# A change to a kernel

A Trainium2 kernel in raw Bass. Each change is traced through the code before it is run; then its result is given, and at the end why.

## The inputs

From the reference program:

~~~python
D_MODEL = 2048
BATCH = 1
SEQ = 256
DEPTH = 1
CHUNK = 64
D_MIX = D_MODEL
NORM_EPS = 1e-6
DSA_WIDTH = D_MIX // 2
DSA_HEAD_DIM = 128
DSA_HEADS = DSA_WIDTH // DSA_HEAD_DIM
IDX_HEADS = 16
IDX_DIM = 64
TOPK_MAX = 256
ROPE_THETA = 10000.0
RWKV_WIDTH = D_MIX - DSA_WIDTH
RWKV_HEAD_DIM = 64
RWKV_HEADS = RWKV_WIDTH // RWKV_HEAD_DIM
DECAY_LORA = 64
AICL_LORA = 64
GATE_LORA = 160
GN_EPS = 64e-5
N_GROUPS = 4
EXPERTS_PER_GROUP = 4
N_EXPERTS = N_GROUPS * EXPERTS_PER_GROUP
TOP_K_IN_GROUP = 2
D_EXPERT = 512
DSA_SPLITS = (DSA_WIDTH, DSA_WIDTH, DSA_WIDTH, IDX_HEADS * IDX_DIM, IDX_DIM, IDX_HEADS)
RWKV_SPLITS = (RWKV_WIDTH, DECAY_LORA, RWKV_WIDTH, RWKV_WIDTH, AICL_LORA, GATE_LORA)
DSA_COLS = sum(DSA_SPLITS)
RWKV_COLS = sum(RWKV_SPLITS)
IN_COLS = DSA_COLS + RWKV_COLS
A_HEADS = 8
A_EXPAND = 128
A_HEAD_V = 128
A_WIDTH = A_HEADS * A_EXPAND
A_CHUNK = 16
B_GROUPS = ((128, 1), (512, 4), (2048, 16))
B_HEADS_PER_GROUP = 4
B_HEAD_DIM = 64
C_WIDTH = 768
def setup_inputs(seed=0):
    out = dict(first_inputs(seed))
    for name, value in second_inputs(seed + 1).items():
        if name != "x":
            out[name + "_2"] = value
    return out
def setup_inputs(seed=0):
    import zlib
    import numpy as np
    out = dict(_drawn_inputs(seed))
    spreads = {}
    factors = {'q_gain': 7.277,
     'k_gain': 8.0,
     'k_k': 22.336,
     'k_a': 3.0,
     'ln_x_w': 6.824,
     'ln_x_b': 26.91,
     'b_route_group': 8.0,
     'b_route_expert': 29.315,
     'rel_bias_2': 49.662,
     'mix_norm_pre_2': 5.194,
     'mix_norm_post_2': 86.251,
     'b_gate_2': 37.926,
     'hgrn_norm_w_2': 53.989,
     'conv_b_2': 64.0,
     'conv_ln_g_2': 200.0,
     'conv_ln_b_2': 200.0,
     'mlp_norm_pre_2': 21.656,
     'mlp_norm_post_2': 88.651,
     'g_ffn': 4.797}
    for name, (base, spread) in spreads.items():
        noise = np.random.default_rng([zlib.crc32(name.encode()), seed]).standard_normal(out[name].shape)
        drawn = base * np.exp(spread * noise) if base else spread * noise
        out[name] = __import__('jax').numpy.asarray(drawn.astype(out[name].dtype))
    for name, factor in factors.items():
        out[name] = (out[name] * factor).astype(out[name].dtype)
    return out
~~~

## The kernel

This version passes the check below. Parts that the changes do not touch are left out, as marked.

~~~python
from contextlib import ExitStack
import numpy as np
import concourse.bass as bass
from concourse import mybir
F32 = mybir.dt.float32
F32R = mybir.dt.float32r
U32 = mybir.dt.uint32
ALU = mybir.AluOpType
ACT = mybir.ActivationFunctionType
AX = mybir.AxisListType
P = 128
D = 2048
S = 256
T = S // P
KT = D // P
RING = 8
FEW = 4
KC = 4
KT_HALF = KT // 2
NB = 512
HD, NH = 128, 8
IH, ID = 16, 64
AW = NH * HD
RH, RN = 16, 64
TOPK = 64
QCH = 64
# ... lines 27 to 33 left out
FE = 512
SLICES = 16
GH, GK = 8, 128
GW = GH * GK
BH, BD = 12, 64
# ... lines 39 to 41 left out
CT = CW // P
# ... lines 43 to 76 left out
def rotary(width):
    half = width // 2
    inv = np.float32(10000.0) ** (-np.arange(half, dtype=np.float32) * np.float32(2.0 / width))
    ang = (np.arange(S, dtype=np.float32)[:, None] * inv[None, :]).astype(np.float32)
    both = np.stack([np.cos(ang.astype(np.float64)), np.sin(ang.astype(np.float64))])
# ... lines 82 to 110 left out
class Steps:
    def __init__(self, engine, sem):
        self.engine, self.sem, self.n = engine, sem, 0
# ... lines 114 to 118 left out
class Ring:
    def __init__(self, nc, sem, buf):
        self.buf = buf
        self.full = [sem(f"slot{i}_full") for i in range(RING)]
        self.free = [sem(f"slot{i}_free") for i in range(RING)]
        self.loads, self.uses = [0] * RING, [0] * RING
# ... lines 125 to 127 left out
    def load(self, sp, slot, src, k, cols=NB, view=None, split_out=None):
        if split_out is None:
            sp.wait_ge(self.free[slot], k)
# ... lines 131 to 134 left out
    def first(self, sp, src, slots=RING, begin=0, view=None, split_out=lambda j: None):
# ... lines 136 to 139 left out
    def rest(self, sp, src, iters, body, split, slots=RING, beside=lambda i, j: None, at_last=lambda: None):
        per = body // slots
# ... lines 142 to 148 left out
        for j in range(slots, body):
            ap = src(iters - 1, j)
            self.load(sp, j % slots, ap, None, ap.shape[-1], None, split.out_of_ring(j - slots, iters - 1))
        for n in range(slots):
            self.loads[n] += iters * per - 1
    def done(self, engine, j, i, body, slots=RING):
        engine.wait_ge(self.free[j % slots], i * (body // slots) + (self.uses[j % slots] + j // slots + 2))
    def used(self, iters, body, slots=RING):
        for n in range(slots):
# ... lines 158 to 169 stand in the diff
        tt = slice(t * P, (t + 1) * P)
        return self.a[0][:, k, tt], self.a[1][:, k, tt]
    def begin_scalar(self, sc, cols=lambda j: NB):
        for q in range(4):
            ks = slice(q * KC, (q + 1) * KC)
            self.nc.scalar.copy(self.a[0][:, ks], self.act[:, ks]).then_inc(self.act_hi, 1)
            if q < 2:
                self.hi(sc, q, 0, cols(q))
    def begin_vector(self, ve, cols=lambda j: NB):
        for q in range(4):
            ks = slice(q * KC, (q + 1) * KC)
            ve.wait_ge(self.act_hi, q + 1)
            self.nc.vector.tensor_tensor(self.a[1][:, ks], self.act[:, ks], self.a[0][:, ks].bitcast(F32),
                                         ALU.subtract).then_inc(self.act_lo, 1)
            if q < 2:
                self.lo(ve, q, 0, cols(q))
    def begin_tensor(self, pe):
        pe.sem_inc(self.half_used, 2)
    def part_hi(self, q):
        ks = slice(q * KC, (q + 1) * KC)
        self.nc.scalar.copy(self.a[0][:, ks], self.act[:, ks]).then_inc(self.act_hi, 1)
    def part_lo(self, ve, q):
        ks = slice(q * KC, (q + 1) * KC)
        ve.wait_ge(self.act_hi, q + 1)
        self.nc.vector.tensor_tensor(self.a[1][:, ks], self.act[:, ks], self.a[0][:, ks].bitcast(F32),
                                     ALU.subtract).then_inc(self.act_lo, 1)
    def chunks(self, make, engine, i, first, last, cols=lambda j: NB):
        for j in range(first, last):
            make(engine, j, i, cols(j))
    def _half(self, j, half):
        return (j % 2) * 2 + half
    def _halves(self, j, half, i):
        return i * (2 * self.body) + (2 * j + half + 1)
    def done(self, engine, j, i=0):
        self.ring.done(engine, j, i, self.body, self.slots)
# ... lines 205 to 210 left out
    def hi_half(self, sc, j, half, i, cols=NB):
        ring, slot = self.ring, j % self.slots
        if half == 0:
            sc.wait_ge(ring.full[slot], i * (16 * (self.body // self.slots)) + 16 * (ring.uses[slot] + j // self.slots + 1))
            sc.wait_ge(self.half_used, i * self.body + (j + 1))
        else:
            self.done(sc, j - 2, i)
        ks = slice(half * self.HALF, (half + 1) * self.HALF)
        self.nc.scalar.copy(self.w[0][:, self._half(j, half), :, 0:cols],
                            self.view[:, slot, ks, 0:cols]).then_inc(self.hi_done, 1)
    def hi(self, sc, j, i, cols=NB):
        for half in range(2):
            self.hi_half(sc, j, half, i, cols)
    def lo_half(self, ve, j, half, i, cols=NB):
        ve.wait_ge(self.hi_done, self._halves(j, half, i))
        ks, q = slice(half * self.HALF, (half + 1) * self.HALF), self._half(j, half)
        self.nc.vector.tensor_tensor(self.w[1][:, q, :, 0:cols], self.view[:, j % self.slots, ks, 0:cols],
                                     self.w[0][:, q, :, 0:cols].bitcast(F32), ALU.subtract).then_inc(self.lo_done, 1)
    def lo(self, ve, j, i, cols=NB):
        for half in range(2):
            self.lo_half(ve, j, half, i, cols)
    def use_half(self, pe, j, half, out, parts, k0, first, last, cols=NB, tiles=T, i=0):
        pe.wait_ge(self.lo_done, self._halves(j, half, i))
        for k in range(self.HALF):
            kk = half * self.HALF + k
            w_hi, w_lo = (w[:, self._half(j, half), k, 0:cols] for w in self.w)
            for t in range(tiles):
                a_hi, a_lo = parts(k0 + kk, t)
                passes = [(a_hi, w_hi), (a_hi, w_lo)] + ([] if a_lo is None else [(a_lo, w_hi)])
                for n, (a, w) in enumerate(passes):
                    mm = self.nc.tensor.matmul(out(t), a, w, start=(first and k == n == 0),
                                               stop=(last and k == self.HALF - 1 and n == len(passes) - 1))
        mm.then_inc(self.half_used if half == 0 else self.ring.free[j % self.slots], 1)
    def use(self, pe, j, i, out, parts, k0, first, last, cols=NB, tiles=T):
        if not self.ready:
# ... lines 246 to 251 stand in the diff
    if isinstance(b, int):
        return view[b, c]
    return view[bass.ds(b, 1), c].rearrange("b p k n -> (b p) k n")
def inverse_root(nc, step, x, y, tmp, asked, rooted):
    step.engine.sem_inc(asked, 1)
# ... lines 257 to 265 left out
class Chip:
    def __init__(self, nc, ctx, dram):
        self.nc, self.dram = nc, dram
        self.psum = ctx.enter_context(nc.psum_tensor("psum", [P, 8, 512], F32))
        self.const = ctx.enter_context(nc.sbuf_tensor("const", [P, MAIN], F32))
        self.ring = Ring(nc, lambda n: ctx.enter_context(nc.semaphore(n)),
                         ctx.enter_context(nc.sbuf_tensor("ring", [P, RING, KC, NB], F32)))
        self.cols = ctx.enter_context(nc.sbuf_tensor("cols", [P, P], F32))
        self.warm = ctx.enter_context(nc.sbuf_tensor("warm", [P, 1], F32))
    def c(self, name):
        at, n = COL[name]
        return self.const[:, at:at + n]
    def warm_root(self):
        self.nc.scalar.activation(self.warm[:], self.c("ones")[:, 0:1], ACT.Sqrt)
class Stage:
    def __init__(self, chip, name):
        self.chip, self.name, self.ctx, self.sems = chip, name, ExitStack(), []
# ... lines 283 to 290 left out
    def sb(self, name, shape, dt=F32, align=32):
        return self.ctx.enter_context(self.chip.nc.sbuf_tensor(f"{self.name}_{name}", shape, dt, align_bytes=align))
    def sem(self, name):
        self.sems.append(self.chip.nc.alloc_semaphore(f"{self.name}_{name}"))
        return self.sems[-1]
    def steps(self, engine, name):
        return Steps(engine, self.sem(name))
class RawRows:
    BANKS = 5
    def __init__(self, chip, st, x, squares, sums, zero, split, gain):
        self.chip, self.x, self.squares, self.sums, self.zero, self.split, self.gain = chip, x, squares, sums, zero, split, gain
        self.rows = st.sb("raw_rows", [P, P])
        self.mean, self.rs, self.tmp = (st.sb(f"raw_{n}", [P, T]) for n in ("mean", "rs", "tmp"))
        (self.loaded, self.gain_in, self.rows_in, self.turned, self.copied, self.cleared, self.x_turned, self.summed,
         self.dve, self.asked, self.rooted, self.factored) = (st.sem(f"raw_{n}") for n in (
             "loaded", "gain_in", "rows_in", "turned", "copied", "cleared", "x_turned", "summed", "dve", "asked",
             "rooted", "factored"))
        self.x_in = [st.sem(f"raw_x_in{t}") for t in range(T)]
        self.par = chip.psum[:, 7, 0:NPAR]
        self.early = CC["g_mix"][1]
# ... lines 311 to 321 left out
        for name, (at, n) in CC.items():
# ... lines 323 to 328 left out
    def tensor(self, pe):
        nc, ident = self.chip.nc, self.chip.c("ident")
# ... lines 331 to 337 left out
    def turns(self, pe, first, end):
        nc, ident = self.chip.nc, self.chip.c("ident")
# ... lines 340 to 358 left out
    def part_lo(self, ve, q):
# ... lines 360 to 364 left out
        ins.then_inc(self.split.act_lo, 1)
# ... lines 366 to 371 left out
    def square(self, sc):
        for t in range(T):
            self.chip.nc.scalar.activation(self.squares[:, t], self.x[:, t], ACT.Square,
                                           accum_out=self.sums[:, t]).then_inc(self.summed, 1)
    def root(self):
        root(self.chip.nc, self.mean[:], self.rs[:], self.asked, self.rooted)
    def factors(self, ve):
# ... lines 379 to 383 left out
        ve.sem_inc(self.factored, 1)
CC = {}
_n = 0
for _k, _r in (("g_mix", KT), ("g_ffn", KT), ("mix_norm_pre_2", KT), ("mlp_norm_pre_2", KT), ("c_2", KT),
               ("conv_b_2", CT), ("conv_ln_g_2", CT), ("conv_ln_b_2", CT), ("hgrn_lb_logits_2", GH)):
    CC[_k] = (_n, _r)
# ... lines 390 to 403 stand in the diff
        nc, step = self.chip.nc, Steps(ve, self.dve)
        step(nc.vector.tensor_reduce(self.mean[:], self.sums, AX.X, ALU.add))
# ... lines 406 to 408 left out
        at = slice(q * NB, (q + 1) * NB)
        for t in range(T):
            ins = self.chip.nc.vector.tensor_scalar(self.y[:, t, at], self.x[:, t, at], self.rs[:, t:t + 1], None, ALU.mult)
            ins.then_inc(self.scaled, 1)
    def tensor(self, pe):
# ... lines 414 to 421 stand in the diff
        g = 2 * q
        sc.wait_ge(self.turned, g + 1)
        for k in (2 * g, 2 * g + 1):
            ins = self.chip.nc.scalar.activation(self.out[:, k], self.bank(g)[:, k % 2 * S:(k % 2 + 1) * S], ACT.Identity,
                                                 scale=self.gain[:, k:k + 1],
                                                 bias=0.0 if self.shift is None else self.shift[:, k:k + 1])
        ins.then_inc(self.left, 1)
    def leave_vector(self, ve, q):
# ... lines 430 to 435 left out
        ins.then_inc(self.left2, 1)
    def parts_hi(self, sc, split):
        self.leave_scalar(sc, 0)
        for q in range(KC):
# ... lines 440 to 442 left out
            sc.wait_ge(self.left2, q + 1)
# ... lines 444 to 453 left out
class Modulation:
    def __init__(self, chip, ctx):
        nc = chip.nc
        self.chip, self.used, self.loaded, self.left, self.start = chip, 0, 0, 0, 0
        self.row = ctx.enter_context(nc.sbuf_tensor("ada_row", [P, NB], F32))
        self.copied, self.stored = (ctx.enter_context(nc.semaphore(f"ada_{n}")) for n in ("copied", "stored"))
        at = CC["c_2"][0]
        self.c = lambda k: chip.cols[:, at + k:at + k + 1].broadcast_to([P, 32])
        self.bank = lambda part: chip.psum[:, 7]
# ... lines 463 to 474 left out
        part, half = divmod(group, 2)
# ... lines 476 to 488 left out
        nc, at = self.chip.nc, CC["c_2"][0]
# ... lines 490 to 525 left out
        ring = self.chip.ring
        self.loads, self.uses, self.start = list(ring.loads), list(ring.uses), self.loaded
        self.loaded += RING
    def end(self, upto):
        ring, n = self.chip.ring, (upto - self.start) // RING
        ring.loads, ring.uses = [x + n - 1 for x in self.loads], [x + n for x in self.uses]
# ... lines 532 to 535 left out
    def use(self, pe, n):
        ring, nc = self.chip.ring, self.chip.nc
        for j in range(self.used, self.used + n):
            part, k = divmod(j, KT)
            if k == 0 and part:
                pe.wait_ge(self.copied, part)
            pe.wait_ge(ring.full[j % RING], 16 * (self.uses[j % RING] + (j - self.start) // RING + 1))
            self.product(pe, j, ring.buf[:, j % RING]).then_inc(ring.free[j % RING], 1)
        self.used += n
# ... lines 545 to 550 left out
    def leave(self, sc):
        last = self.left * KT + KT - 1
# ... lines 553 to 565 left out
def rwkv(chip, mixT, x1, vt, bonus, ada):
    nc, d, bank = chip.nc, chip.dram, chip.psum
# ... lines 568 to 575 left out
    half = lambda i: slice(H * i, H * i + H)
    heads = lambda a: a.rearrange("p t (h c) -> p t h c", h=RH)
    with Stage(chip, "rw") as st:
        cur = st.sb("cur", [P, T, CUR])
        sig_w, rate = (st.sb(n, [P, T, AW]) for n in ("sig_w", "rate"))
        kk, gate = (x1[:, t].rearrange("p (t n) -> p t n", t=T) for t in range(T))
# ... lines 582 to 584 left out
        norm, stat, newton = (st.sb(n, [P, T, RH]) for n in ("norm", "stat", "newton"))
# ... lines 586 to 595 left out
        low = pool_[:, 10240:10240 + 4 * S].rearrange("p (j s) -> p j s", j=4)
# ... lines 597 to 623 left out
        at = lambda r0, a, n: d["proj1"][r0:r0 + S, DSA_COLS + a:DSA_COLS + a + n].rearrange("(t p) n -> p t n", p=P)
# ... lines 625 to 824 left out
                        mm = nc.tensor.transpose(bank[0:n, j, t * P:(t + 1) * P], cur[:, t, at_:at_ + n], chip.c("ident"))
# ... lines 826 to 1020 left out
ORDER_OUT = [(0, 0), (0, 1), (1, 0), (1, 1), (0, 2), (0, 3), (1, 2), (1, 3)] + [(b, c) for b in (2, 3) for c in range(KC)]
def mix_output(chip, mixT, x1, vt, bonus, ada, weights, next_weights):
    nc, d, ring, bank = chip.nc, chip.dram, chip.ring, chip.psum
    body, turns_at, spare = len(ORDER_OUT), 3, 8
# ... lines 1025 to 1027 left out
    sq, gate, v = tall(x1[:, 0]), tall(x1[:, 1]), tall(vt[:])
    pair = lambda b: slice((b % 2) * T, (b % 2) * T + T)
    last = lambda b: max(j for j, at in enumerate(ORDER_OUT) if at[0] == b)
# ... lines 1031 to 1033 left out
        split = Split(st, ring, mixT, body, slots=FEW)
        lnr = st.sb("lnr", [P, 2, AW])
        norm, stat, newton = (st.sb(n, [P, T, RH]) for n in ("norm", "stat", "newton"))
        x_in, left, rows_in, dve, centred, squared, asked, rooted, ready, turned, moved = (
            st.sem(n) for n in ("x_in", "left", "rows_in", "dve", "centred", "squared", "asked", "rooted", "ready",
                                "turned", "moved"))
# ... lines 1040 to 1157 left out
SLOTS = AT[3] + CAP[3]
PITCH, ALIGN = 280, 64
BOTH = 3
LOW = (0, SLOTS + CAP[3], SLOTS + CAP[3] + P, SLOTS)
class RouteInputs:
    def __init__(self, chip, st):
        self.d = chip.dram
        self.w, self.b = st.sb("w", [P, KT, NG + NE]), st.sb("b", [P, NG + NE])
        self.masks = st.sb("masks", [P, NCONST - RT0])
        self.w_in, self.b_in, self.masks_in = (st.sem(n) for n in ("w_in", "b_in", "masks_in"))
# ... lines 1168 to 1175 left out
    nc, bank = chip.nc, chip.psum
    with Stage(chip, name) as st:
        mean, scale, tmp = st.sb("mean", [P, T]), st.sb("scale", [P, T]), st.sb("tmp", [P, T])
        summed, dve, asked, rooted, scaled, turned, hi_made, lo_made = (
            st.sem(n) for n in ("summed", "dve", "asked", "rooted", "scaled", "turned", "hi_made", "lo_made"))
# ... lines 1181 to 1223 left out
class Routing:
    def __init__(self, ctx, nc):
        sb = lambda n, s, dt=F32, align=32: ctx.enter_context(nc.sbuf_tensor(f"rt_{n}", s, dt, align_bytes=align))
        self.order = sb("order", [P, NG], mybir.dt.int32)
        self.share, self.slot_share = sb("share", [P, T, EPG]), sb("slot_share", [P, NG, EPG])
        self.parts = [sb(f"a_{n}", [P, KT, S], F32R, ALIGN) for n in ("hi", "lo")]
        self.slot_parts = sb("s", [P, KT, T * PITCH], F32R)
# ... lines 1231 to 1234 left out
        at = group[ROUNDS[s][0]] * EPG + ROUNDS[s][1]
# ... lines 1236 to 1238 left out
    nc, d, bank = chip.nc, chip.dram, chip.psum
# ... lines 1240 to 1242 left out
        w_parts = [st.sb(f"w_{n}", [P, KT, N], F32R) for n in ("hi", "lo")]
# ... lines 1244 to 1252 left out
        ahead, orders = st.sb("ahead", [P, T, NG]), st.sb("orders", [P, NG])
        slots = st.sb("slots", [P, T, SLOTS], F32R)
        exact = slots[:].bitcast(F32)
        y_hi, y_lo = (st.sb(f"y_{n}", [P, T, D], F32R) for n in ("hi", "lo"))
# ... lines 1257 to 1434 left out
N_UP, PAIRED, LAST = 8, 8, len(ROUNDS) - 1
# ... lines 1436 to 1442 left out
    both = "U0 t U1 d0 U2 d1 U3 d2 d3 U4 u0 U5 u1 U6 u2 U7 u3 u4 T u5 D0 u6 D1 u7 D2 D3"
# ... lines 1444 to 1451 left out
CHUNKS, TURNS_AT = chunk_order()
def experts(chip, x1, rt, back, he, sums, ada, mod, modc, squares, source, next_weights):
    nc, ring, bank, d = chip.nc, chip.ring, chip.psum, chip.dram
    n_up, last, body = N_UP, LAST, len(CHUNKS)
    paired = lambda s: PAIRED < s < last
# ... lines 1457 to 1459 left out
    both = lambda s: rank(s) == BOTH
    wide = lambda s: T * rows(s) if both(s) else rows(s)
    half = CAP[BOTH]
    gate_bank, up_bank = (lambda s: 6 if both(s) and paired(s) else 0), (lambda s: 7 if both(s) and paired(s) else 2)
# ... lines 1464 to 1468 left out
    with Stage(chip, "moe") as st:
        split = Split(st, ring, None, body, ready=rt.parts, align=ALIGN)
        heT = [st.sb(f"heT_{n}", [P, KC, S], F32R, ALIGN) for n in ("hi", "lo")]
# ... lines 1472 to 1475 left out
        act_done, he_done, turned, heT_hi, heT_lo, added, placed, returned = (
            st.sem(n) for n in ("act_done", "he_done", "turned", "heT_hi", "heT_lo", "added", "placed", "returned"))
# ... lines 1478 to 1492 left out
        with nc.Block() as block:
# ... lines 1494 to 1503 left out
                def up(s, q, j):
                    to = (gate_bank, up_bank)[q // KC](s)
                    if q == 0 and s > PAIRED + 1 and rank(s) == 0:
                        pe.wait_ge(added, 4 * (s - 2) + 3)
                    if q == 0 and s == PAIRED + 2:
                        pe.wait_ge(returned, 4 * rank(PAIRED - 1))
                    split.use(pe, j, 0, lambda t: bank[0:wide(s), to + t], parts(s),
                              q % KC * KC, q % KC == 0, q % KC == KC - 1, tiles=tiles(s))
# ... lines 1512 to 1526 left out
                def turn_he(s):
                    n = rows(s)
                    if s:
                        pe.wait_ge(added, 4 * s if s > PAIRED else 4 * (s - 1) + tiles(s))
                    pe.wait_ge(he_done, s + 1)
                    for k in range(KC):
                        for t in range(tiles(s)):
                            at = (k % 2 * T + t if rank(s) == 0 else k) * P
                            mm = nc.tensor.transpose(bank[:, 4 + (k // 2 if rank(s) == 0 else 0), at:at + n],
                                                     he[0:n, t, k * P:(k + 1) * P], chip.c("ident")[0:n, 0:n])
                    mm.then_inc(turned, 1)
# ... lines 1538 to 1565 left out
            def _(sc):
                hi = lambda j0, first, end: split.chunks(split.hi, sc, 0, j0 + first, j0 + end)
                def f(s, j):
                    n = rows(s)
                    ring.done(sc, j, 0, body)
                    if both(s):
                        nc.scalar.copy(he[0:half, 1], bank[half:2 * half, gate_bank(s)]).then_inc(below, 1)
                        return
                    nc.scalar.activation(he[0:n, 0:tiles(s)], bank[0:n, 0:tiles(s)], ACT.Silu).then_inc(act_done, 1)
# ... lines 1575 to 1580 left out
                def turned_hi(s):
                    sc.wait_ge(turned, s + 1)
                    if rank(s) == 0:
                        for k in range(2):
                            ins = nc.scalar.copy(heT[0][:, 2 * k:2 * k + 2], flat(k))
                    else:
                        ins = nc.scalar.copy(heT[0][:, :, 0:rows(s)], one_tile[:, :, 0:rows(s)])
                    ins.then_inc(heT_hi, 1)
# ... lines 1589 to 1613 left out
            def _(ve):
                lo = lambda j0, first, end: split.chunks(split.lo, ve, 0, j0 + first, j0 + end)
# ... lines 1616 to 1635 left out
                def turned_lo(s):
                    ve.wait_ge(heT_hi, s + 1)
                    if rank(s) == 0:
                        for k in range(2):
                            ks = slice(2 * k, 2 * k + 2)
                            ins = nc.vector.tensor_tensor(heT[1][:, ks], flat(k), heT[0][:, ks].bitcast(F32), ALU.subtract)
                    else:
                        n = rows(s)
                        lower = heT[0][:, :, n:2 * n] if both(s) else heT[1][:, :, 0:n]
                        ins = nc.vector.tensor_tensor(lower, one_tile[:, :, 0:n], heT[0][:, :, 0:n].bitcast(F32),
                                                      ALU.subtract)
                    ins.then_inc(heT_lo, 1)
# ... lines 1648 to 1701 left out
def feed_forward(chip, act, out, weights, per, x, squares0, gain, shift, part, post):
    nc, ring, bank, d = chip.nc, chip.ring, chip.psum, chip.dram
# ... lines 1704 to 1706 left out
    n_up = 4
    one = n_up + KC
    body, last = one * per, SLICES - 1
# ... lines 1710 to 1733 stand in the diff
            st.sem(n) for n in ("rows_in", "dve", "squared", "asked", "rooted", "summed", "stored"))
        he_parts = lambda k, t: tuple(x[:, k, t * P:(t + 1) * P] for x in heT)
        final = at(rounds, left, 4, 1)
        def steps(engine, step):
            with engine.Fori(0, rounds) as i:
                for e in range(per):
# ... lines 1740 to 1742 left out
        with nc.Block() as block:
            @block.sync
            def _(sp):
# ... lines 1746 to 1752 left out
                def rows_late():
                    sp.wait_ge(split.act_lo, KT // KC)
                    sp.dma_start(bias, row(d["b_ada_2"][:, at_row])).then_inc(rows_in, 16)
                    sp.dma_start(weight[:], row(d[post])).then_inc(rows_in, 16)
                ring.rest(sp, weights, SLICES // per, body, split, FEW, beside, rows_late)
# ... lines 1758 to 1760 left out
                        sp.wait_ge(summed, 2 * t + n + 1)
                        sp.dma_start(to[t][:, cols], x[:, t, cols]).then_inc(stored, 16)
# ... lines 1763 to 1798 stand in the diff
                mm.then_inc(row_made, 1)
                down(rounds, left, base(left))
            @block.gpsimd
            def _(po):
                step = Steps(po, pool)
                c0 = CC["c_2"][0]
                for k in range(KT):
# ... lines 1806 to 1813 left out
                            step(nc.gpsimd.tensor_tensor(total[:, n], total[:, n], x[:, n], ALU.add))
                    po.sem_inc(spent, 1)
# ... lines 1816 to 1835 stand in the diff
                for n in range(2 * T):
                    t, h = divmod(n, 2)
                    sc.wait_ge(r_summed, n + 1)
                    nc.scalar.activation(out[:, t, half_row(h)], x[:, t, half_row(h)], ACT.Square,
                                         accum_out=n_sums[:, t, h:h + 1]).then_inc(n_summed, 1)
                norm.root()
# ... lines 1842 to 1851 stand in the diff
                        nc.scalar.activation(warm[:], chip.c("ones")[:, 0:1], ACT.Sqrt)
                    sc.wait_ge(added, final + b + 1)
                    for t in range(T):
                        if b:
                            sc.wait_ge(squared, T * (b - 1) + t + 1)
                        nc.scalar.activation(act_[:, t], out[:, t, b * NB:(b + 1) * NB], ACT.Square,
                                             accum_out=squares[:, t, b:b + 1]).then_inc(squared, 1)
                root(nc, ss[:], rs[:], asked, rooted)
# ... lines 1860 to 1875 stand in the diff
                    cols = slice(b * NB, (b + 1) * NB)
                    nc.vector.tensor_tensor(out[:, :, cols], out[:, :, cols], bank[:, pair(b):pair(b) + 2],
# ... lines 1878 to 1890 stand in the diff
                inverse_root(nc, rstep, r_ss[:], r_rs[:], r_nt[:], r_asked, r_rooted)
                for n in range(2 * T):
# ... lines 1893 to 1898 left out
                for q in range(KC):
                    norm.scale(q)
                norm.parts_lo(ve, split, lambda: split.lo_half(ve, 0, 1, 0), lambda: split.lo(ve, 1, 0))
                ve.wait_ge(norm.turned, norm.groups)
                for b in range(4):
                    lo(0, 0, 2 + b, 3 + b)
# ... lines 1905 to 1914 stand in the diff
                    at_b = slice(b * NB, (b + 1) * NB)
                    vstep(nc.vector.tensor_tensor(gate[:, at_b], bank[:, b], bias[:, at_b], ALU.add))
                    vstep(nc.vector.tensor_tensor(gate[:, at_b], gate[:, at_b], weight[:, at_b], ALU.mult))
                for b in range(4):
                    if b < 2:
                        lo(rounds, base(left), 2 + b, 3 + b)
                    if b:
                        done = slice((b - 1) * NB, b * NB)
# ... lines 1923 to 1925 left out
                ve.wait_ge(added, final + 4)
# ... lines 1927 to 1938 left out
        mm = nc.tensor.transpose(bank[:, q * P:(q + 1) * P], x, ident)
# ... lines 1940 to 1942 left out
class Ticks:
    def __init__(self, *parts):
        self.now, self.parts = 0, [[part, next(part)] for part in parts]
# ... lines 1946 to 1951 left out
        while any(due is not None for _, due in self.parts):
            self()
class Rooms:
    def __init__(self, chip, st):
        self.slots = chip.ring.buf[:, FEW:].rearrange("p s k n -> p (s k n)")
        self.work = None
        self.tab, self.most, self.total = st.sb("tab", [BUCKETS + 1, BH]), st.sb("most", [P, 2, 1]), st.sb("total", [P, 2, 1])
# ... lines 1959 to 1964 left out
class BiasRows:
    def __init__(self, chip, st, rooms):
        self.chip = chip
        self.vec = tiled(rooms.flat(0, BH * BVEC), BVEC)
        self.tabw = tiled(rooms.flat(BH * BVEC, BH * P), P)[0:BUCKETS + 1]
        self.hot = tiled(rooms.flat(BH * BVEC + BH * P, len(GROUPS) * BVEC), BVEC)[0:BUCKETS + 1]
        self.tab = rooms.tab
        self.tab_in, self.dve, self.wide, self.made, self.vecs, self.stored = (
            st.sem(n) for n in ("tab_in", "tab_dve", "wide", "bias_made", "vecs", "rows_out"))
# ... lines 1974 to 2003 left out
class Convolution:
    C0, PAD = 4 * GW + 3 * BW, CK - 1
    TAPS = 11
    def __init__(self, chip, st, rooms, yT, start, stored):
        self.chip, self.start, self.stored = chip, start, stored
# ... lines 2009 to 2011 left out
        self.a, self.sq = tiled(rooms.slot(1, 0, T * CW), CW), tiled(rooms.slot(1, 0, CT * S), S)
# ... lines 2013 to 2020 left out
        self.end = start + self.TAPS + 2 * CK
# ... lines 2022 to 2029 left out
        for x, at in ((self.a, self.C0), (self.g, self.C0 + CW)):
            sp.dma_start(x, d["proj2"][:, at:at + CW].rearrange("(t p) n -> p t n", p=P)).then_inc(self.ag_in, 16)
    def tensor(self, pe, bias):
        chip, nc, bank = self.chip, self.chip.nc, self.chip.psum
# ... lines 2034 to 2053 left out
        nc, bank = self.chip.nc, self.chip.psum
# ... lines 2055 to 2069 left out
        nc, bank, acc, step = self.chip.nc, self.chip.psum, self.acc, Steps(ve, self.dve)
# ... lines 2071 to 2077 left out
        n, done = step.n, CT // 2
# ... lines 2079 to 2115 left out
        self.chip, self.yT, self.start, self.stored = chip, yT, start, stored
# ... lines 2117 to 2123 left out
        self.z, self.o, self.sq = self.kh, wide(qh), wide(kh)
        self.at, self.at01 = tiled(rooms.flat(2 * W, GH * T * P), P), tiled(rooms.slot(0, 0, GH * P), P)
# ... lines 2126 to 2139 left out
        self.after = start + self.FIRST + self.EACH * self.LEVELS
# ... lines 2141 to 2163 left out
        nc, bank = self.chip.nc, self.chip.psum
# ... lines 2165 to 2206 left out
        nc, bank, step = self.chip.nc, self.chip.psum, Steps(sc, self.act)
# ... lines 2208 to 2257 left out
        nc, bank, step = self.chip.nc, self.chip.psum, Steps(ve, self.dve)
        at_, n = CC["hgrn_lb_logits_2"]
        logits = self.chip.cols[:, at_:at_ + n]
        e, lb, la, l1, kT, pre, suf, qh, kh, at = (self.e, self.lb, self.la, self.l1, self.kT, self.pre, self.suf, self.qh,
                                                   self.kh, self.at)
# ... lines 2263 to 2488 left out
    def __init__(self, chip, st, rooms, yT, part, post):
        self.chip, self.yT, self.post = chip, yT, post
        self.at = slice(part * D, (part + 1) * D)
        self.merged = yT[:].rearrange("p (t k) s -> p t (k s)", t=T)
        one = T * NB
        self.gate = [[tiled(rooms.slot(0, (3 * n + b) * one, one), NB) for b in range(3)] for n in range(2)]
        self.row, self.bias, self.weight = (rooms.slot(0, at, D) for at in (6 * one, 0, 3 * one))
        self.parts = [st.sb(f"m_{n}", [P, KT, S], F32R, 512) for n in ("hi", "lo")]
        self.junk = st.sb("junk", [P, NB])
        self.gates_in = [st.sem(f"gates_in{n}") for n in range(2)]
        (self.used, self.taken, self.dve, self.turned, self.m_hi, self.m_lo, self.row_in, self.rows_in, self.row_made,
         self.squared, self.left) = (
            st.sem(f"mg_{n}") for n in ("used", "taken", "dve", "turned", "m_hi", "m_lo", "row_in", "rows_in", "row_made",
                                        "squared", "left"))
# ... lines 2503 to 2655 left out
                def square(b):
                    for t in range(T):
                        sc.wait_ge(mg.left, T * b + t + 1)
                        if b or t:
                            sc.wait_ge(mg.squared, T * b + t)
                        nc.scalar.activation(mg.junk[:], bank[:, of_span(b % 3).start + t], ACT.Square,
                                             accum_out=squares[:, t, b:b + 1]).then_inc(mg.squared, 1)
# ... lines 2663 to 3332 left out
~~~

## The check

Each version is built for the chip and then run in the instruction-level simulator with its race detector on. The run must end, and the outputs must be finite and agree with the reference within bounds. A version can fail by a data race, a semaphore race, a deadlock, NaN or inf, wrong values, a read of memory that it has not written, or a refusal by the build. The simulator fills memory that was never written with NaN and refuses most reads of bytes that still belong to an earlier tile.

## Change 1, to the kernel above

~~~diff
--- before.py
+++ after.py
@@ -158,12 +158,16 @@
             self.uses[n] += iters * body // slots
 class Split:
     HALF = KC // 2
-    def __init__(self, stage, ring, act, body, ready=None, slots=RING, width=NB, view=None, align=512):
+    def __init__(self, stage, ring, act, body, ready=None, slots=RING, width=NB, view=None, align=512, paired=False):
         self.view = ring.buf if view is None else view
         self.ring, self.act, self.body, self.nc = ring, act, body, stage.chip.nc
         self.ready, self.slots = ready is not None, slots
         self.w = [stage.sb(f"w_{n}", [P, 4, self.HALF, width], F32R, align) for n in ("hi", "lo")]
-        self.a = ready if self.ready else [stage.sb(f"a_{n}", [P, KT, S], F32R, align) for n in ("hi", "lo")]
+        if paired:
+            self.both = stage.sb("a_both", [P, KT, 2, S], F32R, align)
+            self.a = [self.both[:, :, n] for n in range(2)]
+        else:
+            self.a = ready if self.ready else [stage.sb(f"a_{n}", [P, KT, S], F32R, align) for n in ("hi", "lo")]
         self.hi_done, self.lo_done, self.half_used, self.act_hi, self.act_lo = (
             stage.sem(n) for n in ("hi_done", "lo_done", "half_used", "act_hi", "act_lo"))
     def parts(self, k, t):
@@ -246,6 +250,18 @@
             pe.wait_ge(self.act_lo, k0 // KC + 1)
         for half in range(2):
             self.use_half(pe, j, half, out, parts, k0, first and half == 0, last and half == 1, cols, tiles, i)
+    def use_turned(self, pe, j, half, out, k0, first, last, i=0):
+        pe.wait_ge(self.lo_done, self._halves(j, half, i))
+        q, n_out = self._half(j, half), NB // P
+        for k in range(self.HALF):
+            kk = k0 + half * self.HALF + k
+            for f in range(n_out):
+                cols = slice(f * P, (f + 1) * P)
+                self.nc.tensor.matmul(out(f), self.w[0][:, q, k, cols], self.both[:, kk].rearrange("p a s -> p (a s)"),
+                                      start=first and k == 0, stop=False)
+                mm = self.nc.tensor.matmul(out(f)[:, 0:S], self.w[1][:, q, k, cols], self.both[:, kk, 0],
+                                           start=False, stop=last and k == self.HALF - 1)
+        mm.then_inc(self.half_used if half == 0 else self.ring.free[j % self.slots], 1)
 def weight_blocks(w, cols):
     return w.rearrange("(c k p) (b n) -> b c p k n", p=P, k=KC, n=cols)
 def chunk_of(view, b, c):
@@ -390,14 +406,15 @@
     _n += _r
 NPAR = _n
 class Normed:
-    def __init__(self, chip, st, x, y, sums, out, gain, shift=None):
+    def __init__(self, chip, st, x, y, sums, out, gain, shift=None, banks=(2, 6)):
+        self.banks = banks
         self.chip, self.x, self.y, self.sums, self.out, self.gain, self.shift = chip, x, y, sums, out, gain, shift
         self.mean, self.rs, self.tmp = (st.sb(f"n_{n}", [P, T]) for n in ("mean", "rs", "tmp"))
         self.dve, self.asked, self.rooted, self.scaled, self.turned, self.left, self.left2 = (
             st.sem(f"n_{n}") for n in ("dve", "asked", "rooted", "scaled", "turned", "left", "left2"))
         self.groups = KT // 2
     def bank(self, g):
-        return self.chip.psum[:, 2 + g % 6]
+        return self.chip.psum[:, self.banks[0] + g % self.banks[1]]
     def root(self):
         root(self.chip.nc, self.mean[:], self.rs[:], self.asked, self.rooted)
     def factors(self, ve):
@@ -414,8 +431,8 @@
         nc = self.chip.nc
         for g in range(self.groups):
             pe.wait_ge(self.scaled, T * (g // 2 + 1))
-            if g >= 6:
-                pe.wait_ge((self.left, self.left2)[g % 2], (g - 6) // 2 + 1)
+            if g >= self.banks[1]:
+                pe.wait_ge((self.left, self.left2)[g % 2], (g - self.banks[1]) // 2 + 1)
             turn(nc, pe, self.bank(g), self.chip.c("ident"),
                  [self.y[:, t, k * P:(k + 1) * P] for k in (2 * g, 2 * g + 1) for t in range(T)], self.turned)
     def leave_scalar(self, sc, q):
@@ -1710,24 +1727,24 @@
     rounds, left = divmod(last, per)
     pair = lambda b: 4 if b % 2 == 0 else 6
     base = lambda e: n_up + e * one
-    up_bank = lambda e: (e + 1) % per * T
     at = lambda i, e, step, first: i * (per * step) + (e * step + first)
     with Stage(chip, "mlp") as st:
-        split = Split(st, ring, act, body, slots=FEW)
+        split = Split(st, ring, act, body, slots=FEW, paired=True)
         spare = ring.buf[:, FEW:].rearrange("p s k n -> p s (k n)")
         tiles, total = (spare[:, 0], spare[:, 1]), spare[:, 2]
         w_part = d["w_ada_2"][0][:, at_row].rearrange("(k p) n -> k p n", p=P)
         filled, spent, pool, row_made = [st.sem(f"filled{n}") for n in range(2)], st.sem("spent"), st.sem("pool"), st.sem("row_made")
         n_sums = st.sb("n_sums", [P, T, 2])
-        norm = Normed(chip, st, x, out, n_sums[:], act, gain, shift)
+        norm = Normed(chip, st, x, out, n_sums[:], act, gain, shift, (KC, 4))
         r_ss, r_rs, r_nt = (st.sb(n, [P, T]) for n in ("r_ss", "r_rs", "r_nt"))
         r_dve, r_asked, r_rooted, r_summed, n_summed, cleared = (
             st.sem(n) for n in ("r_dve", "r_asked", "r_rooted", "r_summed", "n_summed", "cleared"))
         half_row = lambda h: slice(h * (D // 2), (h + 1) * (D // 2))
         act_, he = st.sb("act", [P, T, FE]), st.sb("he", [P, T, FE])
         heT = [st.sb(f"heT_{n}", [P, KC, S], F32R, 512) for n in ("hi", "lo")]
-        act_done, he_done, turned, heT_hi, heT_lo, added = (
-            st.sem(n) for n in ("act_done", "he_done", "turned", "heT_hi", "heT_lo", "added"))
+        low, sq = (a[:].rearrange("p t (k s) -> p (t k) s", s=S) for a in (act_, he))
+        low_out, summed_up, he_done, heT_hi, heT_lo, added = (
+            st.sem(n) for n in ("low_out", "summed_up", "he_done", "heT_hi", "heT_lo", "added"))
         weight, squares, warm = st.sb("weight", [P, D]), st.sb("squares", [P, T, D // NB]), st.sb("warm", [P, 1])
         ss, rs, nt = (st.sb(n, [P, T]) for n in ("ss", "rs", "nt"))
         rows_in, dve, squared, asked, rooted, summed, stored = (
@@ -1763,36 +1780,27 @@
                 sp.wait_ge(stored, 16 * 2 * T)
             @block.tensor
             def _(pe):
-                def up(i, e, j0, first, end):
-                    for j in range(first, end):
-                        split.use(pe, j0 + j, i, lambda t: bank[:, up_bank(e) + t], split.parts,
-                                  j * KC, j == 0, j == n_up - 1)
+                def up(i, j0):
+                    for j in range(n_up):
+                        pe.wait_ge(split.act_lo, j + 1)
+                        for half in range(2):
+                            split.use_turned(pe, j0 + j, half, lambda f: bank[:, f], j * KC, j == half == 0,
+                                             j == n_up - 1 and half == 1, i)
                 def down(i, e, j0):
                     pe.wait_ge(heT_lo, at(i, e, 1, 1))
                     for b in range(4):
                         if b > 0:
                             pe.wait_ge(added, at(i, e, 4, b))
                         split.use(pe, j0 + b, i, lambda t, b=b: bank[:, pair(b) + t], he_parts, 0, True, True)
-                def turn_he(i, e):
-                    pe.wait_ge(he_done, at(i, e, 1, 3))
-                    for k in range(KC):
-                        for t in range(T):
-                            q = k % 2 * T + t
-                            mm = nc.tensor.transpose(bank[:, 4 + k // 2, q * P:(q + 1) * P],
-                                                     he[:, t, k * P:(k + 1) * P], chip.c("ident"))
-                    mm.then_inc(turned, 1)
                 def step(i, e):
-                    up(i, e, base(e), 0, n_up // 2)
-                    pe.wait_ge(added, at(i, e, 4, 1))
-                    turn_he(i, e - 1)
-                    up(i, e, base(e), n_up // 2, n_up)
+                    pe.wait_ge(summed_up, at(i, e, 1, 1))
+                    up(i, base(e))
                     down(i, e, base(e) + n_up)
                 split.begin_tensor(pe)
                 norm.tensor(pe)
-                up(0, -1, 0, 0, n_up)
+                up(0, 0)
                 steps(pe, step)
-                pe.wait_ge(added, at(rounds, left, 4, 0))
-                turn_he(rounds, left - 1)
+                pe.wait_ge(he_done, SLICES)
                 pe.wait_ge(spent, KT)
                 for b in range(4):
                     mm = nc.tensor.matmul(bank[:, b], chip.c("ones"), total[:, b * NB:(b + 1) * NB], start=True, stop=True)
@@ -1816,20 +1824,18 @@
             @block.scalar
             def _(sc):
                 hi = lambda i, j0, first, end: split.chunks(split.hi, sc, i, j0 + first, j0 + end)
-                def f(i, e, j):
+                def low_part(i, e, j):
                     ring.done(sc, j, i, body, FEW)
-                    sc.wait_ge(he_done, at(i, e, 1, 2))
-                    nc.scalar.activation(act_[:], bank[:, up_bank(e):up_bank(e) + T], ACT.Relu).then_inc(act_done, 1)
-                def turned_hi(i, e):
-                    sc.wait_ge(turned, at(i, e, 1, 1))
-                    for k in range(2):
-                        ins = nc.scalar.copy(heT[0][:, 2 * k:2 * k + 2], bank[:, 4 + k].rearrange("p (k s) -> p k s", k=2))
-                    ins.then_inc(heT_hi, 1)
+                    nc.scalar.copy(low, bank[:, 0:KC, S:2 * S]).then_inc(low_out, 1)
+                def square_hi(i, e):
+                    sc.wait_ge(he_done, at(i, e, 1, 1))
+                    ring.done(sc, base(e) - 1, i, body, FEW)
+                    nc.scalar.copy(heT[0][:], sq).then_inc(heT_hi, 1)
                 def step(i, e):
                     hi(i, base(e), 2, 4)
-                    turned_hi(i, e)
+                    square_hi(i, e)
                     hi(i, base(e), 4, 6)
-                    f(i, e, base(e) + 3)
+                    low_part(i, e, base(e) + 3)
                     hi(i, base(e), 6, one + 2)
                 root(nc, r_ss[:], r_rs[:], r_asked, r_rooted)
                 split.hi(sc, 0, 0)
@@ -1842,10 +1848,10 @@
                 split.hi(sc, 1, 0)
                 norm.parts_hi(sc, split)
                 hi(0, 0, 2, 6)
-                f(0, -1, 3)
+                low_part(0, -1, 3)
                 hi(0, 0, 6, n_up + 2)
                 steps(sc, step)
-                turned_hi(rounds, left)
+                square_hi(rounds, left)
                 hi(rounds, base(left), 2, KC)
                 for b in range(D // NB):
                     if b == D // NB - 1:
@@ -1860,16 +1866,14 @@
             @block.vector
             def _(ve):
                 lo = lambda i, j0, first, end: split.chunks(split.lo, ve, i, j0 + first, j0 + end)
-                def f(i, e):
-                    ve.wait_ge(act_done, at(i, e, 1, 2))
-                    nc.vector.tensor_tensor(he[:], act_[:], act_[:], ALU.mult).then_inc(he_done, 1)
-                def turned_lo(i, e):
+                def square(n):
+                    ve.wait_ge(low_out, n)
+                    nc.vector.tensor_tensor(low, low, bank[:, 0:KC, 0:S], ALU.add).then_inc(summed_up, 1)
+                    ve.wait_ge(summed_up, n)
+                    nc.vector.scalar_tensor_tensor(sq, low, 0.0, low, ALU.max, ALU.mult).then_inc(he_done, 1)
+                def square_lo(i, e):
                     ve.wait_ge(heT_hi, at(i, e, 1, 1))
-                    for k in range(2):
-                        ks = slice(2 * k, 2 * k + 2)
-                        ins = nc.vector.tensor_tensor(heT[1][:, ks], bank[:, 4 + k].rearrange("p (k s) -> p k s", k=2),
-                                                      heT[0][:, ks].bitcast(F32), ALU.subtract)
-                    ins.then_inc(heT_lo, 1)
+                    nc.vector.tensor_tensor(heT[1][:], sq, heT[0][:].bitcast(F32), ALU.subtract).then_inc(heT_lo, 1)
                 def add(i, e, b, j):
                     ring.done(ve, j, i, body, FEW)
                     ve.wait_ge(added, at(i, e, 4, b + 1))
@@ -1878,13 +1882,12 @@
                                             ALU.add).then_inc(added, 1)
                 def step(i, e):
                     lo(i, base(e), 2, 4)
-                    turned_lo(i, e)
+                    square_lo(i, e)
                     lo(i, base(e), 4, n_up + 2)
-                    f(i, e)
+                    square(at(i, e, 1, 2))
                     for b in range(4):
                         lo(i, base(e), n_up + 2 + b, n_up + 3 + b)
                         add(i, e, b, base(e) + n_up + b)
-                ve.sem_inc(he_done, 1)
                 rstep = Steps(ve, r_dve)
                 rstep(nc.vector.tensor_reduce(r_ss[:], squares0[:], AX.X, ALU.add))
                 rstep(nc.vector.tensor_scalar(r_ss[:], r_ss[:], 1.0 / D, 1e-6, ALU.mult, ALU.add))
@@ -1905,10 +1908,10 @@
                     nc.vector.memset(out[:, :, b * NB:(b + 1) * NB], 0.0).then_inc(cleared, 1)
                 ve.wait_ge(cleared, 4)
                 ve.sem_inc(added, 1)
-                f(0, -1)
+                square(1)
                 vstep = Steps(ve, dve)
                 steps(ve, step)
-                turned_lo(rounds, left)
+                square_lo(rounds, left)
                 ve.wait_ge(rows_in, 32)
                 ve.wait_ge(row_made, 1)
                 for b in range(4):
~~~

### Trace

1. Diff by hunk.
   - Split gains `paired`: one buffer `a_both [P, KT, 2, S]`, with `a` as two views of it.
   - `use_turned` is new. Weights are stationary, `both[:, kk]` is moving, and output goes to `out(f)`, f=0..3.
   - Normed takes `banks`, here (4, 4).
   - feed_forward: `low`/`sq` are views of `act_`/`he`. Semaphores `act_done` and `turned` go, `low_out` and `summed_up` come.
   - PE: up into banks 0..3, `turn_he` removed with its two `added` waits, and a final wait on `he_done`.
   - ScalarE: `low_part`, `square_hi`. VectorE: `square`, `square_lo`; the initial `sem_inc(he_done, 1)` is removed.

2. Shapes and space. `a_both` is 16·2·256·4 = 32 KiB per partition, equal to the two former tensors, so the total does not grow. `act_` is [P,2,512]; "p t (k s) -> p (t k) s" gives [P,4,256] with steps 512 and 256, which merge. `he` is the same. `both[:, kk]` flattens to 512 contiguous moving columns, and the output is 512 fp32, one bank. The lo product writes 256 columns.

3. Arithmetic. Stationary `w[.., cols]` is 128x128, so bank f holds h transposed for features f*128..+127. Columns 0:256 get w_hi·a_hi + w_lo·a_hi, and columns 256:512 get w_hi·a_lo. These are the three former passes. `low` copies columns S:2S; VectorE adds columns 0:S. Then (low max 0)·low equals relu squared. `sq[:, k, s]` has the layout of `heT[:, k, s]`, which `he_parts` slices by token. The values agree.

4. Flags. `j == half == 0` is true only for j=0, half=0, and with k=0 `start` holds on one matmul per bank. It covers all 512 columns and clears then sets the whole bank; every later one adds. Could the 256-column write clear something? It has `start=False`, so no. Stop comes on the last lo matmul; the Trainium skill's PSUM page says the last flag has no effect on the bits.

5. Chunk numbering. The removed `up_bank(e) = (e+1) % per * T` fits per=2: body 16, rounds 7, left 1. Prelude chunks are 0..3; step(0,0) does up 4..7, down 8..11; step(0,1) does up 12..15, down 16..19; step(7,0) does up 116..119, down 120..123; the final down is 124..127. That totals 128 = 16·8. `use_turned` increments `half_used` or the ring's free semaphore once per half, like `use_half`, after all its matmuls. The Trainium skill's tensor page states that matmuls complete in order, so the last `mm` covers the rest.

6. Reuse of banks 0..3. PE step n waits `summed_up >= n+1`. `square(n+1)` raises it after reading columns 0:S, having waited `low_out >= n+1`, so ScalarE's read is also complete. Step 0 waits 1, given by `square(1)`; step 14 (i=7, e=0) waits 15, given by step 13's `square(15)`. The ones-matmul at the end waits `he_done >= 16`. With the initial increment gone, 16 squares give exactly 16, so both readers have finished.

7. Reuse of banks 4..7. The removed `pe.wait_ge(added, at(i, e, 4, 1))` used to protect bank 4. Down b=0 of step n has no `added` wait now. Can it overwrite the previous b=2 sum before the add? It waits `heT_lo >= n+1`, raised by `square_lo` of step n. Before that VectorE passed add b=3 of step n-1, whose wait is `added >= 4(n-1)+4`. With one initial increment that means 4(n-1)+3 adds completed, b=2 among them. Down b=1 waits 4n+1, so every earlier add is done; b=2 waits 4n+2, after this step's b=0 add. The final down reaches 16 by the same chain. Covered.

8. Normed with (4,4). g=4 writes bank 4 after `left >= 1`, which is g=0; g=5 after `left2 >= 1`, g=1; g=7 after `left2 >= 2`, g=3. The first up starts while norm is still draining: up is in 0..3 and norm in 4..7, so no bank is shared. `act_lo` waits 1..4 match the four parts. The last part needs every group to have left, so down's later use of 4..7 is clear. The unprinted `leave_vector` body is not needed for this count.

9. `low` and `sq`. `low_part` of step n follows `square_hi`, which waited `he_done >= n+1`, so the prior reading of `low` is complete. In `square`, the second operation waits `summed_up >= n` before reading what the first wrote. The vector page warns that a same-engine read after write needs this, and it is there. `square_lo` reads `sq` after `heT_hi`, which follows ScalarE's wait on `he_done`.
   The next `square` overwrites `sq` with VectorE's own earlier read before it. That is write after read on one engine, and the wait `summed_up >= n` in `square`, on the increment of a VectorE operation issued after that read, covers it. ScalarE's read of `sq` ended before `heT_hi`. This is the thinnest order here, but it stands.

10. `heT`. `square_hi` waits `ring.done(sc, base(e) - 1, i, ...)`: for n=1 chunk 11, for n=2 chunk 16+3, for the final 7·16+11. Each is the last down chunk of the preceding slice. For n=0 it is chunk 3, harmless. `heT[1]` follows `heT_hi`, so it inherits that order, and VectorE's read of `heT[0]` precedes the down matmuls through `heT_lo`.

11. Deadlock. In step n PE up needs `hi`/`lo` of base..base+3; the first two were made by the prior step (`one + 2`), the others come first in the scalar and vector steps. `hi(base+5)` needs chunk base+3 used, an up chunk that waits on nothing later. `low_part` then feeds `square`. `hi(base+6)` needs down chunk base+4, which needs `heT_lo`, raised earlier. In the prelude `low_part(0,-1,3)` needs chunk 3, and `square(1)` frees PE's first step. At the tail VectorE issues `square_lo` before waiting `row_made`, and PE's ones-matmul needs only `he_done` 16 and `spent`. No cycle appears.

12. Operands. `low_part` reads four PSUM banks, 1024 elements, under ScalarE's limit. The add has one PSUM input. `scalar_tensor_tensor` has two SBUF inputs starting at partition 0. No GpSimd operation touches PSUM.

13. Weighing. The riskiest place is down b=0 without its former `added` wait; `ve.wait_ge(added, at(i, e, 4, b + 1))` ahead of `square_lo`, with `pe.wait_ge(heT_lo, ...)`, closes it. What remains is the `sq` overwrite on one queue and how the builder takes the strided views. The forecast is that this version passes.

Verdict before the run: it passes the check (chance of passing: 84 in 100).

### Result

The version passed the check. It also gave the right result on a Trainium2 chip.

## Why change 1 passed

A near version failed with a data race:

~~~text
PsumBankConflict: PSUM bank conflict (core 0): PE WRITE(psum) and the earlier Activation READ(psum) both use PSUM bank 2, partitions 0-31, and nothing orders them: the earlier instruction is Activation instruction #1482 and engine PE is only synchronized with Activation instructions through #1477.
Prior Instruction I-24708 : ACT Activation out=[dt.float32@h2T_set+3328:[[4096, 128], [1, 256]]] in=[dt.float32@psum_set+1280:[[4096, 128], [1, 256]], dt.float32@modc_set+61:[[96, 128], [1, 1]], dt.float32@modc_set+77:[[96, 128], [1, 1]], 0] func=ActivationFunctionType.Identity  update:S[mlp_n_left]++1
[cut]
~~~

From that version to this one:

~~~diff
--- before.py
+++ after.py
@@ -407,5 +407,6 @@
 NPAR = _n
 class Normed:
-    def __init__(self, chip, st, x, y, sums, out, gain, shift=None):
+    def __init__(self, chip, st, x, y, sums, out, gain, shift=None, banks=(2, 6)):
+        self.banks = banks
         self.chip, self.x, self.y, self.sums, self.out, self.gain, self.shift = chip, x, y, sums, out, gain, shift
         self.mean, self.rs, self.tmp = (st.sb(f"n_{n}", [P, T]) for n in ("mean", "rs", "tmp"))
@@ -414,5 +415,5 @@
         self.groups = KT // 2
     def bank(self, g):
-        return self.chip.psum[:, 2 + g % 6]
+        return self.chip.psum[:, self.banks[0] + g % self.banks[1]]
     def root(self):
         root(self.chip.nc, self.mean[:], self.rs[:], self.asked, self.rooted)
@@ -431,6 +432,6 @@
         for g in range(self.groups):
             pe.wait_ge(self.scaled, T * (g // 2 + 1))
-            if g >= 6:
-                pe.wait_ge((self.left, self.left2)[g % 2], (g - 6) // 2 + 1)
+            if g >= self.banks[1]:
+                pe.wait_ge((self.left, self.left2)[g % 2], (g - self.banks[1]) // 2 + 1)
             turn(nc, pe, self.bank(g), self.chip.c("ident"),
                  [self.y[:, t, k * P:(k + 1) * P] for k in (2 * g, 2 * g + 1) for t in range(T)], self.turned)
@@ -1735,5 +1736,5 @@
         filled, spent, pool, row_made = [st.sem(f"filled{n}") for n in range(2)], st.sem("spent"), st.sem("pool"), st.sem("row_made")
         n_sums = st.sb("n_sums", [P, T, 2])
-        norm = Normed(chip, st, x, out, n_sums[:], act, gain, shift)
+        norm = Normed(chip, st, x, out, n_sums[:], act, gain, shift, (KC, 4))
         r_ss, r_rs, r_nt = (st.sb(n, [P, T]) for n in ("r_ss", "r_rs", "r_nt"))
         r_dve, r_asked, r_rooted, r_summed, n_summed, cleared = (
~~~

The change widens the first up product from two token-tile banks to `lambda f: bank[:, f]`, banks 0 to 3, while `Normed` may still be emptying its transposes. PE enters chunk 0 after `pe.wait_ge(split.act_lo, j + 1)`, value 1. That vouches for the first activation part and for groups 0 to 3, not for groups 4 to 7. The call with `(KC, 4)` makes `bank(g)` give 4 + g % 4, so norm stays in 4 to 7. Down reuses 4 to 7 only after the up has waited for `act_lo` 4, all four parts.

The near version kept `2 + g % 6`. Its message names an Activation read at `psum_set+1280`, which is 2·512 + 256: bank 2, second half. The output `h2T_set+3328` is 13·256, so k = 13, group 6, and 2 + 6 % 6 = 2. PE wrote bank 2 knowing Activation only through #1477 while the reader is #1482. Group 7 goes to bank 3, so the next PE writes to bank 2 after group 6 are `out(2)` of the first up. Before the change that up used banks 0 and 1: `(e + 1) % per * T` with e = -1 is 0.

The deciding rule, from the message and the PSUM skill page, is that two engines on one bank and quadrant must be ordered.

The trace in hindsight. Step 8 decided it: norm in 4 to 7, the first up in 0 to 3, and `act_lo` at 4 before down reuses norm's banks. Step 13 ranked down b=0 as riskier, and step 7 closes that one correctly with `heT_lo` behind the add wait. Step 5 takes per=2 by inference, since its value is not printed. Steps 5 to 7 use a `steps` helper partly left out, and step 8 relies on `parts_hi` and `leave_vector`, also partly left out. The run settles the two open doubts: the build accepts the rearranged views, and the `sq` overwrite on the vector queue raised no race; the right result on the chip agrees.

To carry over. When a matmul's output is spread over more PSUM banks, check which earlier stage may still be reading the added banks, and whether the first wait covers its last group or only its first part.
